# Forward pass of a mixed-attention transformer with memory and feed-forward layers

A Trainium2 kernel in Tile, and a series of changes to it. Each change is traced through the code, then its result is given.

The kernel keeps 512 tokens by 1024 features in `self.x` and runs attention and feed-forward layers over them, with weight products made from high and low F32R parts by `mm3`. `Sched` is a model of the engines that runs at build time: each generator asks for tokens, futures and engine time, and emits its instruction when its request is chosen, so the emission order is the program order. All large working tiles share the tag "s" with 37 buffers and all matmul outputs share eight PSUM banks. Except for the tile `row` in `t5_rows`, a task draws a token for a slot or bank before it uses one and returns it by `put` only after it has emitted the last access. Tile adds the semaphores that make each reader wait for its writer.

## The inputs

The reference program's inputs, by name, type and shape:

~~~text
x: float32 [1, 512, 1024]
mem: float32 [1, 256, 1024]
w_in_a: float32 [1, 1024, 1536]
sink_a: float32 [1, 12]
w_in_b: float32 [1, 1024, 2560]
rpb_b: float32 [1, 12, 15, 31]
t5_table: float32 [32, 12]
w_mem_kv: float32 [2, 1024, 512]
w_out: float32 [2, 1024, 1024]
w_gu: float32 [2, 1024, 5632]
w_down: float32 [2, 2816, 1024]
norm_mix_pre: float32 [2, 1024]
norm_mix_post: float32 [2, 1024]
norm_mem: float32 [2, 1024]
norm_ffn_pre: float32 [2, 1024]
norm_ffn_post: float32 [2, 1024]
norm_mix_g_2: float32 [1, 1024]
w_in_2: float32 [1, 1024, 5888]
b_gate_2: float32 [1, 2048]
w_up_dil_2: float32 [1, 256, 1024]
w_up_sb_2: float32 [1, 512, 1024]
w_out_2: float32 [1, 1024, 1024]
norm_mlp_g_2: float32 [1, 1024]
w_mlp_in_2: float32 [1, 1024, 4096]
w_mlp_out_2: float32 [1, 4096, 1024]
norm_final_g_2: float32 [1024]
~~~

## The kernel

This version passes the check below. Parts that the changes do not touch are left out, as marked.

~~~python
import math
from contextlib import ExitStack
import numpy as np
import concourse.bass as bass
import concourse.tile as tile
from concourse import mybir
from concourse._compat import with_exitstack
F32 = mybir.dt.float32
F32R = mybir.dt.float32r
BF16 = mybir.dt.bfloat16
I32 = mybir.dt.int32
AF = mybir.ActivationFunctionType
ALU = mybir.AluOpType
AX = mybir.AxisListType
PSUM = bass.MemoryType.PSUM
S = 512
D = 1024
P = 128
HD = 64
NKT = D // P
NTB = S // P
D_FF = 2816
D_FF_2 = 4096
EPS = 1e-6
NEG = -1e30
CAPS = dict(raw=2, w=8, q=2, k=4, p=5, pT=3, h=3, gain=2, f0=2, tmp=3, act=16, jit=8, bias=4, y=2,
            proj=3, S=4, tr=2, o=2)
DIL = (1, 4, 16)
CUBE = math.sqrt(0.375)
def _f(t):
    return t.bitcast(F32)
class Fut:
    def __init__(self):
        self.t, self.val = None, None
    def set(self, t, val=None):
        self.t, self.val = t, val
class Sched:
    LAT = {"PE": 0.24, "DVE": 0.2, "ACT": 0.16, "POOL": 0.2, "SP": 0.0}
    YIELD = {"DVE": 0.1, "ACT": 0.1}
    def __init__(self):
        self.t = dict.fromkeys(self.LAT, 0.0)
        self.tasks, self.seq = [], 0
        self.free, self.cap, self.used = {}, {}, {}
    def pool(self, kind, n):
        self.free[kind] = [0.0] * n
    def spawn(self, gen, prio):
        self.seq += 1
        task = [prio, self.seq, gen, None]
        self.tasks.append(task)
        self.advance(task, None)
        return task
    def advance(self, task, value):
        try:
            task[3] = task[2].send(value)
        except StopIteration:
            self.tasks.remove(task)
    def put(self, kind, t, sub=None, n=1):
        self.free[kind] += [t] * n
        if sub:
            self.used[sub] -= n
    def try_get(self, kind, sub, n):
        f = self.free[kind]
        if len(f) < n or (sub and self.used.get(sub, 0) + n > self.cap.get(sub, 99)):
            return None
        f.sort()
        r = f[n - 1]
        del f[:n]
        if sub:
            self.used[sub] = self.used.get(sub, 0) + n
        return r
    def run(self):
        while self.tasks:
            moved = True
            while moved:
                moved = False
                for task in sorted(self.tasks, key=lambda k: k[:2]):
                    rq = task[3]
                    if rq[0] == "fut" and rq[1].t is not None:
                        self.advance(task, rq[1])
                        moved = True
                    elif rq[0] == "get":
                        r = self.try_get(*rq[1:])
                        if r is not None:
                            self.advance(task, r)
                            moved = True
            if not self.tasks:
                break
            best = None
            for task in self.tasks:
                rq = task[3]
                if rq[0] != "op":
                    continue
                _, eng, ready, dur = rq
                now = self.t[eng]
                key = (max(now, ready) + self.YIELD.get(eng, 0.0) * task[0], task[0], task[1])
                if best is None or key < best[0]:
                    best = (key, task)
            if best is None:
                for t in self.tasks:
                    print("blocked", t[0], t[2].__name__, t[3], t[2].gi_frame and t[2].gi_frame.f_lineno)
                raise RuntimeError(f"stuck: free {({k: len(v) for k, v in self.free.items()})} used {self.used}")
            task = best[1]
            _, eng, ready, dur = task[3]
            fin = max(self.t[eng], ready) + dur
            self.t[eng] = fin
            self.advance(task, fin + self.LAT[eng])
def dve(n, ptr=0, fast=False):
    return 0.068 + n * (0.00052 if fast else 0.00104167) + 0.06 * ptr
def act(n, psum=True, ptr=0, acc=0):
    return n * 0.0008333 + (0.051 if psum else 0.094) + 0.093 * (ptr + acc)
MM = lambda n: max(n, 256) * 0.00041667 + 0.002
class Halves:
    def __init__(self, hi, lo):
        self.hi, self.lo = hi, lo
    def at(self, k):
        return self.hi[k // 4][:, k % 4], self.lo[k // 4][:, k % 4]
class Chunk:
    def __init__(self, name, i):
        self.name, self.i = name, i
        self.half = [Fut(), Fut()]
class Builder:
    NS = 37
    def __init__(self, tc, ctx, aps, stop=None):
        self.tc, self.nc, self.ctx, self.ap = tc, tc.nc, ctx, aps
        self.stop = stop
        self.S = Sched()
        self.ring = 0.0
    def setup(self):
        tc, nc, ctx = self.tc, self.nc, self.ctx
        pool = lambda name, **kw: ctx.enter_context(tc.tile_pool(name=name, bufs=1, **kw))
# ... lines 131 to 134 left out
        self.ident = self.const.tile([P, P], F32, name="ident")
        self.x = self.const.tile([P, NTB, D], F32, name="x")
        self.h = Halves(*[[self.const.tile([P, 4, S], F32R, name=f"h{a}{b}") for b in range(2)] for a in range(2)])
        self.sink = self.const.tile([P, 24], F32, name="sink")
        self.bg = self.const.tile([P, 16], F32, name="bgate")
        self.rc = self.const.tile([P, 4], F32, name="rc")
        self.maskb = self.const.tile([P, 3, 31], F32, name="maskb")
        self.cm = self.const.tile([P, P], F32, name="cmask")
        self.sel = self.const.tile([4, 256], F32, name="sel")
        for j, c in enumerate((4.0 * CUBE, 4.0)):
            nc.gpsimd.memset(self.rc[:, j:j + 1], c / D)
            nc.gpsimd.memset(self.rc[:, 2 + j:3 + j], c * EPS)
        sc = self.S
        sc.pool("slot", self.NS)
        sc.pool("bank", 8)
        sc.cap.update(CAPS)
        self.order = []
        self.hready = None
    def tile_slot(self, shape, dtype=F32, name="s"):
        return self.sp.tile(list(shape), dtype, tag="s", name=name, bufs=self.NS)
    def bank(self, name="b"):
        return self.psum.tile([P, S], F32, tag="b", name=name, bufs=8)
    def arrival(self, issued, kb):
        self.ring = max(self.ring, issued) + kb * 0.00283
        return self.ring + 2.3
    def gdma(self, out, in_, ready=0.0):
        fin = yield ("op", "POOL", ready, 1.04)
        self.nc.gpsimd.dma_start(out, in_)
        kb = 4
        for n in out.shape:
            kb *= n
        return self.arrival(fin - self.S.LAT["POOL"], kb / 1024)
    def bcast(self, name, i, n, out, ready=0.0):
        a = self.ap[name]
        return (yield from self.gdma(out, bass.AP(tensor=a.tensor, offset=a.offset + i * n, ap=[[0, P], [1, n]]), ready))
    def chunk(self, name, i):
        c = Chunk(name, i)
        self.order.append(c)
        return c
    def loader(self):
        nc, sc = self.nc, self.S
        for n, c in enumerate(self.order):
            r = yield ("get", "slot", "raw", 1)
            raw = self.tile_slot((P, 2, 512), name="raw")
            fin = yield ("op", "SP", r, 0.06)
            nc.sync.dma_start(raw.rearrange("p a b -> p (a b)"), self.ap[c.name][c.i])
            busy = self.arrival(fin, 512)
            rel = [0]
            for h in range(2):
                sc.spawn(self.split(c, h, raw, busy, rel), 3 if n >= 8 else 0.55)
    def split(self, c, h, raw, ready, rel):
        nc, sc = self.nc, self.S
        r = yield ("get", "slot", "w", 1)
        w = self.tile_slot((P, 2, 512), F32R, name="w")
        t = yield ("op", "ACT", max(ready, r), act(512, False))
        nc.scalar.copy(w[:, 0], raw[:, h])
        t = yield ("op", "DVE", t, dve(512))
        nc.vector.tensor_tensor(w[:, 1], raw[:, h], _f(w[:, 0]), ALU.subtract)
        rel[0] += 1
        if rel[0] == 2:
            sc.put("slot", t, "raw")
        c.half[h].set(t, w)
    def mm3(self, out, a, b, first, last):
        nc = self.nc
        (ah, al), (bh, bl) = a, b
        nc.tensor.matmul(out, ah, bh, start=first, stop=False)
        nc.tensor.matmul(out, ah, bl, start=False, stop=False)
        nc.tensor.matmul(out, al, bh, start=False, stop=last)
    def h_time(self, tbs=range(NTB)):
        t = 0.0
        for tb in tbs:
            f = yield ("fut", self.hready[tb])
            t = max(t, f.t)
        return t
    def fm(self, c, n=S, h=None, ht=None):
        sc = self.S
        if ht is None:
            ht = yield from self.h_time()
        h = h or self.h
        r = yield ("get", "bank", "proj", 1)
        ps = self.bank()
        for half in range(2):
            f = yield ("fut", c.half[half])
            w = f.val.rearrange("p a (k c) -> p a k c", k=4)
            for j in range(4):
                k = 4 * half + j
                t = yield ("op", "PE", max(r, ht, f.t), 3 * MM(n))
                hh, hl = h.at(k)
                self.mm3(ps[:, :n], (w[:, 0, j], w[:, 1, j]), (hh[:, :n], hl[:, :n]), k == 0, k == NKT - 1)
            sc.put("slot", t, "w")
        return ps, t
    def fm_first(self, cs):
        sc = self.S
        r = yield ("get", "bank", None, len(cs))
        ps = [self.bank() for _ in cs]
        fins = []
        for th in range(2):
            ht = yield from self.h_time((2 * th, 2 * th + 1))
            ts = slice(256 * th, 256 * th + 256)
            for n in range(2 * len(cs)):
                half, i = divmod(n, len(cs)) if th == 0 else (n % 2, n // 2)
                p = ps[i]
                f = yield ("fut", cs[i].half[half])
                w = f.val.rearrange("p a (k c) -> p a k c", k=4)
                for j in range(4):
                    k = 4 * half + j
                    t = yield ("op", "PE", max(r, ht, f.t), 3 * MM(256))
                    hh, hl = self.h.at(k)
                    self.mm3(p[:, ts], (w[:, 0, j], w[:, 1, j]), (hh[:, ts], hl[:, ts]), k == 0, k == NKT - 1)
                if th == 1:
                    sc.put("slot", t, "w")
                    if half == 1:
                        fins.append((p, t))
        self.S.used["proj"] = self.S.used.get("proj", 0) + len(cs)
        self.S.cap["w"] = 8
        return fins
    def vals(self, cs, blocks, outs, fut, h=None, ht=None):
        nc, sc = self.nc, self.S
        if ht is None:
            ht = yield from self.h_time()
        h = h or self.h
        ws, tw = [], 0.0
        for c in cs:
            for half in range(2):
                f = yield ("fut", c.half[half])
# ... lines 260 to 262 left out
        for b, view in enumerate(blocks):
            r = yield ("get", "bank", "proj", 1)
            ps = self.bank()
            for k in range(NKT):
                w = ws[k // 2]
                t = yield ("op", "PE", max(r, tw, ht), 3 * MM(256))
                hh, hl = h.at(k)
                self.mm3(ps[:, :256], (view(hh), view(hl)), (w[:, 0, k % 2], w[:, 1, k % 2]),
                         k == 0, k == NKT - 1)
            done = Fut()
            sc.spawn(self.evac_one(outs[b], ps[:, :256], t, "proj", done), 2)
            last.append(done)
        sc.put("slot", t, "w", 4)
        sc.spawn(self.join(last, fut), 2)
    def join(self, futs, out):
        t = 0.0
        for f in futs:
            g = yield ("fut", f)
            t = max(t, g.t)
        out.set(t, out.val)
    def pick(self, ready, n, psum=True):
        a = max(self.S.t["ACT"], ready) + act(n, psum)
        d = max(self.S.t["DVE"], ready) + dve(n, fast=not psum)
        return ("ACT", act(n, psum)) if a < d else ("DVE", dve(n, fast=not psum))
    def copy(self, eng, out, in_):
        if eng == "ACT":
            self.nc.scalar.copy(out, in_)
        else:
            self.nc.vector.tensor_copy(out, in_)
    def evac_one(self, out, ps, ready, sub, done):
        eng, d = self.pick(ready, 256)
        t = yield ("op", eng, ready, d)
        self.copy(eng, out, ps)
        self.S.put("bank", t, sub)
        done.set(t)
    def rsqrt(self, ssa, ssb, ta, tb):
        nc = self.nc
        w = self.small.tile([P, 8], F32, tag="rs", name="rs", bufs=8)
        v, r, u, z = w[:, 0:2], w[:, 2:3], w[:, 3:4], w[:, 4:5]
        t = yield ("op", "DVE", ta, 0.13)
        nc.vector.scalar_tensor_tensor(v, self.rc[:, 0:2], ssa, self.rc[:, 2:4], ALU.mult, ALU.add)
        t = yield ("op", "DVE", max(t, tb), 0.13)
        nc.vector.scalar_tensor_tensor(v, self.rc[:, 0:2], ssb, v, ALU.mult, ALU.add)
        t = yield ("op", "DVE", t, 0.07)
        nc.vector.tensor_scalar(r.bitcast(I32), w[:, 1:2].bitcast(I32), -0.5, float(0x5F3759DF - 2 ** 31),
                                ALU.mult, ALU.add)
        t = yield ("op", "DVE", t, 0.13)
        nc.vector.scalar_tensor_tensor(u, r, w[:, 0:1], r, ALU.mult, ALU.mult)
        t = yield ("op", "DVE", t, 0.07)
        nc.vector.scalar_tensor_tensor(z, u, -1.25 / CUBE, u, ALU.add, ALU.mult)
        t = yield ("op", "DVE", t, 0.07)
        nc.vector.scalar_tensor_tensor(r, z, 1.875, r, ALU.add, ALU.mult)
        t = yield ("op", "DVE", t, 0.13)
        nc.vector.scalar_tensor_tensor(u, r, w[:, 1:2], r, ALU.mult, ALU.mult)
        t = yield ("op", "DVE", t, 0.07)
        nc.vector.scalar_tensor_tensor(r, u, -3.0, r, ALU.add, ALU.mult)
        return r, t
    def sums(self):
        return self.small.tile([P, 2], F32, tag="ss", name="ss", bufs=16)
    def sumsq(self, src, ss, ready, psum):
        n = src.shape[-1]
        t = yield ("op", "ACT", ready, act(n, psum, 0, 1))
        junk = self.small.tile([P, 512], BF16, tag="junk", name="junk", bufs=1)
        self.nc.scalar.activation(junk[:, :n], src, AF.Square, accum_out=ss)
        return t
    def load_gain(self, name, i=0, at=None):
        f = Fut()
        def task():
            r = yield ("get", "slot", "gain", 1)
            g = self.tile_slot((P, D), name="gain")
            if at is None:
                t = yield from self.bcast(name, i, D, g, r)
            else:
                yield ("op", "SP", r, 0.06)
                a = self.ap[name]
                self.nc.sync.dma_start(g, bass.AP(tensor=a.tensor, offset=a.offset + i * D, ap=[[0, P], [1, D]]))
                t = self.arrival(max(r, at), 512)
            f.set(t, g)
        self.S.spawn(task(), 1 if at is None else 0.3)
        return f
    def normed(self, src, gain, ready, sums=None):
        nc = self.nc
        if sums is None:
            ss = self.sums()
            ts = []
            for a in range(2):
                t = yield from self.sumsq(src[:, 512 * a:512 * a + 512], ss[:, a:a + 1], ready, False)
                ts.append(t)
        else:
            ss, ts = sums
        a = 0 if ts[0] <= ts[1] else 1
        r, t = yield from self.rsqrt(ss[:, a:a + 1], ss[:, 1 - a:2 - a], ts[a], ts[1 - a])
        g = yield ("fut", gain)
        if isinstance(g.val, Fut):
            g = yield ("fut", g.val)
        rs = yield ("get", "slot", "h", 1)
        h = self.tile_slot((P, D), name="h")
        tr = max(t, g.t, rs)
        out = []
        for a in range(2):
            cs = slice(512 * a, 512 * a + 512)
            t = yield ("op", "DVE", tr, dve(512, 1))
            nc.vector.scalar_tensor_tensor(h[:, cs], src[:, cs], r, g.val[:, cs], ALU.mult, ALU.mult)
            out.append(t)
        return h, out
    def spread(self, h, tb, out, ready, grid=False, sub="h"):
        nc, sc = self.nc, self.S
        ends = 0.0
        for half in range(2):
            rb = yield ("get", "bank", "tr", 1)
            ps = self.bank("ht")
            t = yield ("op", "PE", max(ready[half], rb), 0.44)
            for j in range(4):
                k = 4 * half + j
                nc.tensor.transpose(ps[:, j * P:(j + 1) * P], h[:, k * P:(k + 1) * P], self.ident)
            if half == 1 and sub:
                sc.put("slot", t, sub)
            hh, hl = out.hi[half], out.lo[half]
            if grid:
                src = ps.rearrange("p (k r c) -> p k r c", k=4, r=2)
                view = lambda z: z.rearrange("p k (c r) -> p k r c", r=8)[:, :, 2 * tb:2 * tb + 2]
            else:
                src = ps.rearrange("p (k t) -> p k t", k=4)
                view = lambda z: z[:, :, tb * P:(tb + 1) * P]
            t = yield ("op", "ACT", t, act(512))
            nc.scalar.copy(view(hh), src)
            t = yield ("op", "DVE", t, dve(512))
            nc.vector.tensor_tensor(view(hl), src, _f(view(hh)), ALU.subtract)
            sc.put("bank", t, "tr")
            ends = max(ends, t)
        return ends
    def norm_block(self, tb, gain, ready, fut, grid=False, sums=None):
        h, t = yield from self.normed(self.x[:, tb], gain, ready, sums)
        t = yield from self.spread(h, tb, self.h, t, grid)
        fut.set(t)
    def new_h(self):
        self.hready = [Fut() for _ in range(NTB)]
        return self.hready
    def out_product(self, cs, nk, act_of, post, nxt, tail=8):
        nc, sc = self.nc, self.S
        npair = nk // 2
        tail = min(tail, nk)
        f0 = None
        ssa = [self.sums() for _ in range(NTB)]
        if post is not None:
            yield ("get", "slot", "f0", 2)
            f0 = [self.tile_slot((P, 2, 512), name="f0") for _ in range(2)]
        first = [Fut() for _ in range(NTB)]
        for half in range(2):
            rb = yield ("get", "bank", None, NTB)
            acc = [self.bank("acc") for _ in range(NTB)]
            held = []
            for k in range(nk):
                if half == 1 and k >= nk - tail:
                    sc.cap["w"] = 16
                fa = yield ("fut", act_of(k, half))
# ... lines 419 to 437 left out
    def out_mm(self, acc, item, tb, nk):
        k, w, (ah, al, _), ready = item
        ts = slice(tb * P, (tb + 1) * P)
        t = yield ("op", "PE", ready, 3 * MM(512))
        self.mm3(acc, (ah[:, ts], al[:, ts]), (w[:, 0], w[:, 1]), k == 0, k == nk - 1)
        return t
    def first_half(self, tb, acc, ready, f0, ss, post, done):
        nc, sc = self.nc, self.S
        if f0 is None:
# ... lines 447 to 459 left out
    def sum_task(self, src, ss, ready, done):
        t = yield from self.sumsq(src, ss, ready, False)
        done.set(t)
    def second_half(self, tb, acc, ready, f0, ss, first, post, nxt):
        nc, sc = self.nc, self.S
        x = self.x[:, tb]
# ... lines 466 to 498 left out
        yield from nxt(tb, ta, (ss, [ts[a].t for a in range(2)]))
    def to_norm(self, name, i, grid=False, at=None):
        g = self.load_gain(name, i, at)
        futs = self.new_h()
        def nxt(tb, t, sums=None):
            yield from self.norm_block(tb, g, t, futs[tb], grid, sums)
            if tb == NTB - 1:
                self.S.put("slot", self.S.t["DVE"], "gain")
        return nxt
# ... lines 508 to 542 left out
    def pair_scores(self, q, kk, qv, kv, n, ready):
        nc = self.nc
        k, kl = kk
        r = yield ("get", "bank", "S", 2)
        views = [self.bank("s")[:, :n] for _ in range(2)]
        t = yield ("op", "PE", max(r, ready), 4 * MM(n))
        for j in range(2):
            nc.tensor.matmul(views[j], qv(q[:, j]), kv(k[:, j]), start=True, stop=False)
        for j in range(2):
            a = slice(64 * j, 64 * j + 64)
            nc.tensor.matmul(views[j], qv(q[a, j]), kv(kl[a]), start=False, stop=True)
        return views, t
# ... lines 555 to 590 left out
    def pv_pair(self, oT, cols, pTs, chunks, vals, ready):
        nc = self.nc
        t = yield ("op", "PE", ready, 0.27 * len(chunks))
        for c, (_, m) in enumerate(chunks):
            for j in range(2):
                nc.tensor.matmul(oT[64 * j:64 * j + 64, cols], vals(c, j), pTs[j][:m, c],
                                 start=c == 0, stop=c == len(chunks) - 1)
        self.S.put("slot", t, "pT")
        return t
    def soft_unit(self, s, ready, n, bias=None, view=lambda z: z, sink=None, divide=True, st=None):
# ... lines 601 to 604 left out
        if st is None:
            own = self.small.tile([P, 8], F32, tag="st", name="st", bufs=16)
# ... lines 607 to 618 left out
        for j in range(2):
# ... lines 620 to 630 left out
            if sink:
                t = yield ("op", "ACT", tb[j], 0.19)
                nc.scalar.activation(own[:, 4 + j:5 + j], sink(j)[1], AF.Exp, bias=nm)
                te.append(t)
        t = max(te)
# ... lines 636 to 645 left out
    def o_split(self, ps, o, ready, fut, perm=lambda z: z, sub="o"):
        nc, sc = self.nc, self.S
        hi, lo = o[:, 0], o[:, 1]
        t = yield ("op", "ACT", ready, act(512))
        nc.scalar.copy(perm(hi), ps)
        t = yield ("op", "DVE", t, dve(512))
        nc.vector.tensor_tensor(perm(lo), ps, _f(perm(hi)), ALU.subtract)
        if sub:
            sc.put("bank", t, sub)
        fut.set(t, (hi, lo, lambda z: sc.put("slot", z)))
    def pair(self, unit, units, fq, fk, fv, ofut, freek, perm=None, more=()):
        sc = self.S
# ... lines 658 to 661 left out
        for f in more:
            b = yield ("fut", f)
            ready = max(ready, b.t)
        rb = yield ("get", "bank", "o", 1)
        oT = self.bank("o")
        done = [Fut() for _ in range(units)]
        for i in range(units):
            sc.spawn(unit(i, q.val, k.val, oT, max(ready, rb), done[i]), 2 + 0.001 * self.npair)
        self.npair += 1
        t = 0.0
# ... lines 672 to 675 left out
        freek(t)
        if isinstance(ofut, Fut):
            yield from self.pair_end(oT, t, ofut, perm)
        else:
            yield from ofut(oT, t)
    def pair_end(self, oT, t, ofut, perm):
        yield ("get", "slot", None, 1)
        o = self.tile_slot((P, 2, S), F32R, name="o")
        if perm is None:
            yield from self.o_split(oT, o, t, ofut)
        else:
            yield from self.o_split(oT.rearrange("p (c r) -> p c r", r=8), o, t, ofut, perm)
    def memory_jobs(self, i, ck, cv):
        nc, sc = self.nc, self.S
        fk, fv = [Fut(), Fut()], Fut()
        hf = [Fut(), Fut()]
        hold, g = {}, Fut()
        def block(tb):
            r = yield ("get", "slot", "h", 1)
            m = self.tile_slot((P, D), name="m")
            t = yield ("op", "SP", r, 0.06)
            nc.sync.dma_start(m, self.ap["mem"][tb * P:(tb + 1) * P])
            ready = self.arrival(t, 512)
            if tb == 1:
                g.set(0.0, self.load_gain("norm_mem", i, at=t))
            h, t = yield from self.normed(m, g, ready)
            sc.put("slot", t[1], "h")
            t = yield from self.spread(h, tb, hold["m"], t)
            hf[tb].set(t)
            if tb == 1:
                sc.put("slot", t, "gain")
        def start(prio):
            yield ("get", "slot", None, 4)
            hold["m"] = Halves(*[[self.tile_slot((P, 4, 256), F32R, name="mh") for _ in range(2)] for _ in range(2)])
            for tb in range(2):
                sc.spawn(block(tb), prio + 0.01 * tb)
        def jobs():
            t = 0.0
            for f in hf:
                z = yield ("fut", f)
                t = max(t, z.t)
            for j in range(2):
                ps, tp = yield from self.fm(ck[j], 256, hold["m"], t)
                sc.spawn(self.k_out(ps, 256, tp, fk[j], "mk"), 2)
            yield ("get", "slot", "mv", 1)
            fv.val = self.tile_slot((P, 2, 256), name="mv")
            yield from self.vals(cv, [lambda z, b=b: z[:, b * P:(b + 1) * P] for b in range(2)],
                                 [fv.val[:, b] for b in range(2)], fv, hold["m"], t)
            sc.put("slot", sc.t["PE"], None, 4)
            sc.cap["w"] = 8
        return start, jobs, fk, fv
    def mem_unit(self, v, pr):
        def unit(i, q, kk, oT, ready, done):
            qs = slice(i * P, (i + 1) * P)
            s, t = yield from self.pair_scores(q, kk, lambda z: z[:, qs], lambda z: z[:, :256], 256, ready)
            p, t = yield from self.soft_unit(s, t, 256)
            chunks = [(0, P), (P, P)]
            pT, t = yield from self.transposed(p, chunks, t)
            t = yield from self.pv_pair(oT, qs, pT, chunks,
                                        lambda c, j: v[:, c, (2 * pr + j) * 64:(2 * pr + j) * 64 + 64], t)
            done.set(t)
        return unit
    def t5_rows(self, fut):
        nc, sc = self.nc, self.S
        r = yield ("get", "slot", "p", 1)
        w = self.tile_slot((33, 2, S), name="t5")
        tab, oh = w[:, 0, :12], w[:, 1]
        yield ("op", "POOL", r, 0.06)
        nc.gpsimd.memset(tab, NEG)
        t = yield from self.gdma(oh, self.ap["t5_hot"], r)
        t2 = yield from self.gdma(tab[:32], self.ap["t5_table"], r)
        rb = yield ("get", "bank", None, 1)
        ps = self.bank()
        t = yield ("op", "PE", max(t, t2, rb) + 8, 0.86)
        nc.tensor.matmul(ps[:12], tab, oh, start=True, stop=True)
        row = self.tile_slot((12, S), name="row")
        t = yield ("op", "DVE", t, dve(S))
        nc.vector.tensor_copy(row, ps[:12])
        sc.put("bank", t)
        dr = self.tc.dram_tile([12, S], F32, name="t5rows")
        t = yield from self.gdma(dr, row, t)
        sc.put("slot", t, "p")
        fut.set(t, dr)
    def bias_a(self, rows, heads, fut):
        f = yield ("fut", rows)
        r = yield ("get", "slot", "bias", 1)
        b = self.tile_slot((P, 2, 384), name="bias")
        for j, h in enumerate(heads):
            t = yield from self.gdma(b[:, j], bass.AP(tensor=f.val.tensor, offset=f.val.offset + h * S,
                                                      ap=[[1, P], [1, 384]]), max(f.t, r))
        fut.set(t, b)
    def layer_a(self, pl):
        nc, sc = self.nc, self.S
        rows = Fut()
        sc.spawn(self.t5_rows(rows), 1.5)
        fsink = Fut()
        def sinks():
            t = yield from self.bcast("sink_a", 0, 12, self.sink[:, :12])
            t = yield ("op", "DVE", t + 8, 0.08)
            nc.vector.tensor_scalar(self.sink[:, 12:], self.sink[:, :12], -1.0, None, ALU.mult)
            fsink.set(t)
        sc.spawn(sinks(), 1)
        _, mjobs, mk, mv = self.memory[0]
        yield from mjobs()
        fk, fv = [Fut(), Fut()], Fut()
        ofut = [Fut() for _ in range(8)]
        left = [3, 3]
        def freek(kvp):
            def f(t):
                left[kvp] -= 1
                if left[kvp] == 0:
                    sc.put("slot", t, "k", 2)
            return f
        def unit_of(pr, fb):
            kvp, g = divmod(pr, 3)
            heads = [6 * kvp + g, 6 * kvp + 3 + g]
            def unit(i, q, kk, oT, ready, done):
# ... lines 793 to 800 left out
                chunks = [(c * P, P) for c in range(n // P)]
                pT, t = yield from self.transposed(p, chunks, t)
                t = yield from self.pv_pair(
                    oT, qs, pT, chunks,
                    lambda c, j: fv.val[:, k0 // P + c, (2 * kvp + j) * 64:(2 * kvp + j) * 64 + 64], t)
                done.set(t)
            return unit
        def kjob(j, z=None):
            ps, t = z or (yield from self.fm(pl["k"][j]))
            sc.spawn(self.k_out(ps, S, t, fk[j]), 1.2)
        def qjob(pr, z=None):
            fq, fb = Fut(), Fut()
            heads = [6 * (pr // 3) + pr % 3, 6 * (pr // 3) + 3 + pr % 3]
            sc.spawn(self.bias_a(rows, heads, fb), 1.5)
            ps, t = z or (yield from self.fm(pl["q"][pr]))
            sc.spawn(self.q_out(ps, t, fq), 1.2)
            def fin(t):
                freek(pr // 3)(t)
                sc.put("slot", t, "bias")
            sc.spawn(self.pair(unit_of(pr, fb), NTB, fq, fk[pr // 3], fv, ofut[pr], fin, more=(fb, fsink)), 2)
        first = yield from self.fm_first(pl["k"][:1] + pl["q"][:3])
        yield from kjob(0, first[0])
# ... lines 823 to 834 left out
    def when(self, futs, f):
        t = 0.0
        for z in futs:
            g = yield ("fut", z)
            t = max(t, g.t)
        f(t)
    def mem_pairs(self, cs, mk, mv, ofut, perm=None):
        sc = self.S
        for pr in range(2):
            fq = Fut()
            ps, t = yield from self.fm(cs[pr])
            sc.spawn(self.q_out(ps, t, fq), 1.2)
            yield ("fut", mv)
            sc.spawn(self.pair(self.mem_unit(mv.val, pr), NTB, fq, mk[pr], mv, ofut[pr],
                               lambda t: sc.put("slot", t, "mk"), perm), 2)
# ... lines 850 to 863 left out
    def layer_b(self, pl):
# ... lines 865 to 890 left out
                def vals(c, j):
                    h = 2 * (pr % 2) + j
                    sh, sl, _, m = vch[c]
                    return v[sh].val[:m, sl, 64 * h:64 * h + 64]
# ... lines 895 to 897 left out
        def shifted(g):
            r = yield ("get", "slot", None, 1)
            z = self.tile_slot((P, NTB, 256), name="vs")
            t = yield ("fut", fv[g])
            yield from self.gdma(z[:64], t.val[64:], max(r, t.t))
            t = yield from self.gdma(z[64:, :3], t.val[:64, 1:], max(r, t.t))
            fs[g].set(t + 0.5, z)
        for pr in range(6):
# ... lines 906 to 913 left out
            if pr % 2 == 0:
# ... lines 915 to 917 left out
                sc.spawn(shifted(g), 1.2)
            def fin(t):
                sc.put("slot", t, "k", 2)
                sc.put("slot", t, "bias", 2)
# ... lines 922 to 950 left out
        def room(j):
            if j % 2 == 0:
                yield ("get", "slot", None, 1)
                slots.append(self.tile_slot((P, 2, S), name="act"))
# ... lines 955 to 979 left out
        def splits():
            yield from splitter(0)
            yield from splitter(1)
        sc.spawn(splits(), 1.4)
        yield from self.out_product(co, nf, lambda k, half: jit[k, half], post(), nxt())
    def dil_order(self, d):
        if d == 1:
            return ([lambda z, b=b: z[:, b * P:(b + 1) * P] for b in range(NTB)], lambda z: z, lambda z: z)
        un = lambda z: z.rearrange("p (i r) -> p r i", r=4)
        return ([lambda z, b=b: un(z)[:, b] for b in range(NTB)], un, lambda z: z.rearrange("p (r i) -> p r i", r=4))
    def dilated(self, pl, ofut):
# ... lines 991 to 995 left out
        for g, d in enumerate(DIL):
# ... lines 997 to 1000 left out
            def load_bias(fb=fb, nb=nb, b0=b0):
                r = yield ("get", "slot", "bias", 1)
                b = self.tile_slot((P, 4, nb), name="dbias")
                t = yield from self.gdma(b, self.ap["bias_dil"][:, b0:b0 + 4 * nb].rearrange("p (h n) -> p h n", h=4), r)
                fb.set(t + 0.5, b)
            sc.spawn(load_bias(), 1.5)
            st = self.small.tile([P, 2, NTB, 4], F32, tag=f"dst{g}", name="dst")
# ... lines 1008 to 1103 left out
        def tt(out, a, b, op, t):
            t = yield ("op", "DVE", t, dve(S))
            nv.tensor_tensor(out, a, b, op)
            return t
# ... lines 1108 to 1207 left out
        def gate(j, br, ps, ready, r):
            t = yield ("op", "ACT", max(ready, r), act(S, True, 1))
            nc.scalar.activation(gts[j][:, br], ps, AF.Sigmoid, bias=self.bg[:, 8 * br + j:8 * br + j + 1])
            sc.put("bank", t, "proj")
            gf[j][br].set(t)
# ... lines 1213 to 1260 left out
    def dump(self):
        for tb in range(NTB):
            yield ("op", "SP", self.S.t["DVE"] + 1, 0.1)
            self.nc.sync.dma_start(self.ap["out"][tb * P:(tb + 1) * P], self.x[:, tb])
# ... lines 1265 to 1319 left out
    def stream(self):
# ... lines 1321 to 1335 left out
        def consts():
            for o, n in ((self.maskb, "mask_b"), (self.cm, "mask_sb"), (self.sel, "sel"), (self.bg, "b_gate_2")):
                yield from self.gdma(o, self.ap[n], 30.0)
# ... lines 1339 to 1363 left out
        if self.stop == "mix2":
            yield from self.h_time()
            return (yield from self.dump())
        def fin():
            g = self.load_gain("norm_final_g_2")
            def nxt(tb, t, sums):
                h, ts = yield from self.normed(self.x[:, tb], g, t, sums)
                for a in range(2):
                    cs = slice(512 * a, 512 * a + 512)
                    t = yield ("op", "SP", ts[a], 0.06)
                    nc.sync.dma_start(self.ap["out"][tb * P:(tb + 1) * P, cs], h[:, cs])
                sc.put("slot", t, "h")
            return nxt
        yield from self.ffn(p["in"], p["mo"], D_FF_2 // P, False, lambda: None, fin)
    def twice(self, futs):
        n = [0] * len(futs)
        out = {}
        def get(k, half):
            if (k, half) not in out:
                f = Fut()
                out[k, half] = f
                def task():
                    z = yield ("fut", futs[k])
                    def done(t):
                        n[k] += 1
                        if n[k] == 2:
                            self.S.put("slot", t)
                    f.set(z.t, (z.val[0], z.val[1], done))
                self.S.spawn(task(), 0)
            return out[k, half]
        return get
    def build(self):
        with self.tc.manual_schedule():
            self.setup()
            self.pl = self.plan()
            self.S.spawn(self.stream(), 5)
            self.S.run()
def _cols(w, tiles):
    w = w[:, tiles].reshape(NKT, P, -1, P)
    return w.transpose(2, 1, 0, 3).reshape(-1, P, 1024)
def _rows(w, ncols):
    kper = 1024 // ncols
    k, c = w.shape
    w = w.reshape(k // (P * kper), kper, P, c // ncols, ncols)
    return w.transpose(3, 0, 2, 1, 4).reshape(-1, P, 1024)
def _t5_hot():
    rel = 255 - np.arange(512)
    n = -rel
    half, exact = 16, 8
    ret = np.where(n < 0, half, 0)
    n = np.abs(n)
    edges = np.array([8, 12, 16, 23, 32, 46, 64, 91])
    large = exact + np.searchsorted(edges, n, side="right") - 1
    large = np.minimum(large, half - 1)
    bucket = ret + np.where(n < exact, n, large)
    hot = np.zeros((33, 512), np.float32)
    far = np.abs(rel) > 128
    hot[bucket[~far], np.arange(512)[~far]] = 1.0
    hot[32, far] = 1.0
    return hot
def _mask_b():
    m = np.full((16, 8, 3, 8, 31), NEG, np.float32)
    for a in range(16):
        for v, lo in enumerate((a, max(a, 8), min(a, 8))):
            m[a, :, v, :, 15 - lo:31 - lo] = 0.0
    return m[:, :, :, 0].reshape(P, 3, 31)
def _bias_dil():
    slopes = np.exp2(np.float32(-8.0) * np.arange(1, 13, dtype=np.float32) / np.float32(12))
    out = []
    q = np.arange(P)[:, None]
    steps = q + 128 - np.arange(256)[None]
    ok = (steps >= 0) & (steps <= 128)
    for h in range(4):
        out.append(np.where(ok, -slopes[h] * steps.astype(np.float32), np.float32(NEG)))
    steps = q - np.arange(P)[None]
    for h in range(4, 8):
        out.append(np.where(steps >= 0, -slopes[h] * (steps * 4).astype(np.float32), np.float32(NEG)))
    same = steps % 4 == 0
    for h in range(8, 12):
        out.append(np.where((steps >= 0) & same, -slopes[h] * (steps * 4).astype(np.float32), np.float32(NEG)))
    return np.concatenate(out, axis=1).astype(np.float32)
def _layout(inp):
    i = {k: np.asarray(v) for k, v in inp.items()}
    a = {"x": i["x"][0], "mem": i["mem"][0]}
    hc = lambda h: list(range(64 * h, 64 * h + 64))
    wa = i["w_in_a"][0]
    qa = [c for kv in range(2) for g in range(3) for h in (6 * kv + g, 6 * kv + 3 + g) for c in hc(h)]
    a["w_in_a"] = np.concatenate([
        _cols(wa, list(range(768, 1024))), _rows(wa[:, 1024:1280], 256),
        _cols(wa, qa), _cols(wa, list(range(1280, 1536)))])
    wb = i["w_in_b"][0]
    a["w_in_b"] = np.concatenate([
        _cols(wb, slice(0, 1536)), _rows(wb[:, 1536:2304], 256), _cols(wb, slice(2304, 2560))])
    a["w_mem_kv"] = np.concatenate([
        b for l in range(2) for b in (_cols(i["w_mem_kv"][l], slice(0, 256)), _rows(i["w_mem_kv"][l][:, 256:], 256))])
    order = qa + list(range(768, 1024))
    a["w_out0"] = _rows(i["w_out"][0][order], 512)
    a["w_out1"] = _rows(i["w_out"][1], 512)
    gu = np.concatenate([np.arange(h * D_FF + P * j, h * D_FF + P * j + P) for j in range(D_FF // P) for h in range(2)])
    for l in range(2):
        a[f"w_gu{l}"] = _cols(i["w_gu"][l], gu)
        a[f"w_down{l}"] = _rows(i["w_down"][l], 512)
    w2 = i["w_in_2"][0]
    a["w_in_2"] = np.concatenate([
        _cols(w2, slice(0, 1536)), _rows(w2[:, 1536:2304], 256), _cols(w2, slice(2304, 3328)),
        _rows(w2[:, 3328:3840], 256), _cols(w2, slice(3840, 5888))])
    a["w_up_dil_2"] = _rows(i["w_up_dil_2"][0], 512)
    a["w_up_sb_2"] = _rows(i["w_up_sb_2"][0], 256)
    a["w_out_2"] = _rows(i["w_out_2"][0], 512)
    a["w_mlp_in_2"] = _cols(i["w_mlp_in_2"][0], slice(0, D_FF_2))
    a["w_mlp_out_2"] = _rows(i["w_mlp_out_2"][0], 512)
    a["b_gate_2"] = i["b_gate_2"][0].reshape(16, P).T
    r = i["rpb_b"][0, :, ::-1, ::-1].reshape(-1)
    a["rpb_rev"] = np.concatenate([np.zeros(8, r.dtype), r, np.zeros(8, r.dtype)])
    for n in ("norm_mix_pre", "norm_mix_post", "norm_mem", "norm_ffn_pre", "norm_ffn_post",
              "norm_mix_g_2", "norm_mlp_g_2", "norm_final_g_2", "sink_a", "t5_table"):
        a[n] = i[n]
    a["ident"] = np.eye(P, dtype=np.float32)
    a["t5_hot"] = _t5_hot()
    a["mask_b"] = _mask_b()
    a["bias_dil"] = _bias_dil()
    a["mask_sb"] = np.where(np.arange(P)[None] < np.arange(P)[:, None], 0.0, NEG).astype(np.float32)
    sel = np.zeros((4, 256), np.float32)
    for h in range(4):
        sel[h, 64 * h:64 * h + 64] = 1.0
    a["sel"] = sel
    return {k: np.ascontiguousarray(v) for k, v in a.items()}
@with_exitstack
def tile_kernel(ctx: ExitStack, tc: tile.TileContext, aps, stop=None):
    Builder(tc, ctx, aps, stop).build()
def kernel(**inputs):
# ... lines 1495 to 1498 left out
    for name, a in _layout(inputs).items():
        arrays[f"in_{name}_dram"] = a
        aps[name] = nc.dram_tensor(f"in_{name}_dram", a.shape, mybir.dt.from_np(a.dtype), kind="ExternalInput").ap()
    aps["out"] = nc.dram_tensor("out_0_dram", (S, D), F32, kind="ExternalOutput").ap()
# ... lines 1503 to 1507 left out
~~~

## The check

Each version is built for the chip and then run in the instruction-level simulator with its race detector on. The run must end, and the outputs must be finite and agree with the reference within bounds. A version can fail by a data race (a PSUM bank conflict among them), a semaphore race, a deadlock, NaN or inf, wrong values, a read of memory that it has not written, or a refusal by the build. The simulator fills memory that was never written with NaN and refuses most reads of bytes that still belong to an earlier tile. Tile gives a tile its slot at its first write; tiles of one tag take their slots in the order in which the code first writes them, while other ready work may be reordered; a deadlock over slots is found when the kernel is built.

## Change 1, to the kernel above

This one passes the check and is taken as given; a later change starts from it.

~~~diff
--- before.py
+++ after.py
@@ -23,8 +23,15 @@
 D_FF_2 = 4096
 EPS = 1e-6
 NEG = -1e30
-CAPS = dict(raw=2, w=8, q=2, k=4, p=5, pT=3, h=3, gain=2, f0=2, tmp=3, act=16, jit=8, bias=4, y=2,
+CAPS = dict(raw=2, w=8, q=2, k=4, p=3, pT=3, h=3, gain=2, f0=2, tmp=3, act=16, jit=8, bias=4, y=2,
             proj=3, S=4, tr=2, o=2)
+RATE = 1.45 / 512
+LATENCY = 2.3
+T5 = 8.0
+PA = 1
+MB = 0.01
+EARLY = 8
+EPRI = 0.55
 DIL = (1, 4, 16)
 CUBE = math.sqrt(0.375)
 def _f(t):
@@ -35,7 +42,8 @@
     def set(self, t, val=None):
         self.t, self.val = t, val
 class Sched:
-    LAT = {"PE": 0.24, "DVE": 0.2, "ACT": 0.16, "POOL": 0.2, "SP": 0.0}
+    LAT = {"PE": 0.27, "DVE": 0.2, "ACT": 0.16, "POOL": 0.2, "SP": 0.0}
+    OWN = 0.2
     YIELD = {"DVE": 0.1, "ACT": 0.1}
     def __init__(self):
         self.t = dict.fromkeys(self.LAT, 0.0)
@@ -103,7 +111,7 @@
             _, eng, ready, dur = task[3]
             fin = max(self.t[eng], ready) + dur
             self.t[eng] = fin
-            self.advance(task, fin + self.LAT[eng])
+            self.advance(task, fin + (self.OWN if dur < 0.2 and eng == "DVE" else self.LAT[eng]))
 def dve(n, ptr=0, fast=False):
     return 0.068 + n * (0.00052 if fast else 0.00104167) + 0.06 * ptr
 def act(n, psum=True, ptr=0, acc=0):
@@ -155,8 +163,8 @@
     def bank(self, name="b"):
         return self.psum.tile([P, S], F32, tag="b", name=name, bufs=8)
     def arrival(self, issued, kb):
-        self.ring = max(self.ring, issued) + kb * 0.00283
-        return self.ring + 2.3
+        self.ring = max(self.ring, issued) + kb * RATE
+        return self.ring + LATENCY
     def gdma(self, out, in_, ready=0.0):
         fin = yield ("op", "POOL", ready, 1.04)
         self.nc.gpsimd.dma_start(out, in_)
@@ -708,7 +716,7 @@
             yield ("get", "slot", None, 4)
             hold["m"] = Halves(*[[self.tile_slot((P, 4, 256), F32R, name="mh") for _ in range(2)] for _ in range(2)])
             for tb in range(2):
-                sc.spawn(block(tb), prio + 0.01 * tb)
+                sc.spawn(block(tb), prio + MB * tb)
         def jobs():
             t = 0.0
             for f in hf:
@@ -771,7 +779,7 @@
         fsink = Fut()
         def sinks():
             t = yield from self.bcast("sink_a", 0, 12, self.sink[:, :12])
-            t = yield ("op", "DVE", t + 8, 0.08)
+            t = yield ("op", "DVE", t + T5, 0.08)
             nc.vector.tensor_scalar(self.sink[:, 12:], self.sink[:, :12], -1.0, None, ALU.mult)
             fsink.set(t)
         sc.spawn(sinks(), 1)
~~~

## Change 2, on top of change 1

~~~diff
--- before.py
+++ after.py
@@ -189,7 +189,7 @@
             busy = self.arrival(fin, 512)
             rel = [0]
             for h in range(2):
-                sc.spawn(self.split(c, h, raw, busy, rel), 3 if n >= 8 else 0.55)
+                sc.spawn(self.split(c, h, raw, busy, rel), 3 if n >= EARLY else EPRI)
     def split(self, c, h, raw, ready, rel):
         nc, sc = self.nc, self.S
         r = yield ("get", "slot", "w", 1)
@@ -239,20 +239,19 @@
         for th in range(2):
             ht = yield from self.h_time((2 * th, 2 * th + 1))
             ts = slice(256 * th, 256 * th + 256)
-            for n in range(2 * len(cs)):
-                half, i = divmod(n, len(cs)) if th == 0 else (n % 2, n // 2)
-                p = ps[i]
-                f = yield ("fut", cs[i].half[half])
-                w = f.val.rearrange("p a (k c) -> p a k c", k=4)
-                for j in range(4):
-                    k = 4 * half + j
-                    t = yield ("op", "PE", max(r, ht, f.t), 3 * MM(256))
-                    hh, hl = self.h.at(k)
-                    self.mm3(p[:, ts], (w[:, 0, j], w[:, 1, j]), (hh[:, ts], hl[:, ts]), k == 0, k == NKT - 1)
+            for c, p in zip(cs, ps):
+                for half in range(2):
+                    f = yield ("fut", c.half[half])
+                    w = f.val.rearrange("p a (k c) -> p a k c", k=4)
+                    for j in range(4):
+                        k = 4 * half + j
+                        t = yield ("op", "PE", max(r, ht, f.t), 3 * MM(256))
+                        hh, hl = self.h.at(k)
+                        self.mm3(p[:, ts], (w[:, 0, j], w[:, 1, j]), (hh[:, ts], hl[:, ts]), k == 0, k == NKT - 1)
+                    if th == 1:
+                        sc.put("slot", t, "w")
                 if th == 1:
-                    sc.put("slot", t, "w")
-                    if half == 1:
-                        fins.append((p, t))
+                    fins.append((p, t))
         self.S.used["proj"] = self.S.used.get("proj", 0) + len(cs)
         self.S.cap["w"] = 8
         return fins
~~~

This change makes `fm_first` finish both weight halves of one chunk before the next in its first token pass, and names two split parameters. Two things are to be checked: whether all "w" tiles of `cs` can be held together until their last read in the second pass, and whether each bank's `k` steps remain one unbroken accumulation group per token half.

`layer_a` calls `self.fm_first(pl["k"][:1] + pl["q"][:3])`, four chunks, and `split` draws one "w" token per half, so eight tiles. The only `sc.put("slot", t, "w")` here stands under `if th == 1`, so all eight are held together, as in the version it starts from, and `w=8` grants eight. The second pass of that version already went chunk by chunk through `n % 2, n // 2`, so the returns keep their order, each after the last `mm3` on its half.

Every chunk has its own bank `p`. Per pass it receives `k` 0 to 7 in ascending order, 24 matmuls into `p[:, ts]`, with `start` on the first and `stop` on the last. The Trainium skill's page on PSUM says that a starting matmul clears the written-bits of the whole 2 KiB bank but not its data. The second pass starts after all 24 matmuls of the first half, so it cuts no open sum, and the finished columns keep their values.

Verdict: it passes the check.

Result: the version passed the check.

## Change 3, on top of change 2

~~~diff
--- before.py
+++ after.py
@@ -23,13 +23,10 @@
 D_FF_2 = 4096
 EPS = 1e-6
 NEG = -1e30
-CAPS = dict(raw=2, w=8, q=2, k=4, p=3, pT=3, h=3, gain=2, f0=2, tmp=3, act=16, jit=8, bias=4, y=2,
-            proj=3, S=4, tr=2, o=2)
 RATE = 1.45 / 512
 LATENCY = 2.3
 T5 = 8.0
 PA = 1
-MB = 0.01
 EARLY = 8
 EPRI = 0.55
 DIL = (1, 4, 16)
@@ -155,7 +152,8 @@
         sc = self.S
         sc.pool("slot", self.NS)
         sc.pool("bank", 8)
-        sc.cap.update(CAPS)
+        sc.cap.update(raw=2, w=8, q=2, k=4, p=3, pT=3, h=3, gain=2, f0=2, tmp=3, act=16, jit=8, bias=4, y=2,
+                      proj=3, S=4, tr=2, o=2)
         self.order = []
         self.hready = None
     def tile_slot(self, shape, dtype=F32, name="s"):
@@ -360,8 +358,6 @@
         a = 0 if ts[0] <= ts[1] else 1
         r, t = yield from self.rsqrt(ss[:, a:a + 1], ss[:, 1 - a:2 - a], ts[a], ts[1 - a])
         g = yield ("fut", gain)
-        if isinstance(g.val, Fut):
-            g = yield ("fut", g.val)
         rs = yield ("get", "slot", "h", 1)
         h = self.tile_slot((P, D), name="h")
         tr = max(t, g.t, rs)
@@ -696,16 +692,16 @@
         nc, sc = self.nc, self.S
         fk, fv = [Fut(), Fut()], Fut()
         hf = [Fut(), Fut()]
-        hold, g = {}, Fut()
+        hold = {}
         def block(tb):
             r = yield ("get", "slot", "h", 1)
             m = self.tile_slot((P, D), name="m")
             t = yield ("op", "SP", r, 0.06)
             nc.sync.dma_start(m, self.ap["mem"][tb * P:(tb + 1) * P])
             ready = self.arrival(t, 512)
-            if tb == 1:
-                g.set(0.0, self.load_gain("norm_mem", i, at=t))
-            h, t = yield from self.normed(m, g, ready)
+            if tb == 0:
+                hold["g"] = self.load_gain("norm_mem", i, at=t)
+            h, t = yield from self.normed(m, hold["g"], ready)
             sc.put("slot", t[1], "h")
             t = yield from self.spread(h, tb, hold["m"], t)
             hf[tb].set(t)
@@ -715,7 +711,7 @@
             yield ("get", "slot", None, 4)
             hold["m"] = Halves(*[[self.tile_slot((P, 4, 256), F32R, name="mh") for _ in range(2)] for _ in range(2)])
             for tb in range(2):
-                sc.spawn(block(tb), prio + MB * tb)
+                sc.spawn(block(tb), prio + 0.01 * tb)
         def jobs():
             t = 0.0
             for f in hf:
@@ -751,9 +747,10 @@
         nc.gpsimd.memset(tab, NEG)
         t = yield from self.gdma(oh, self.ap["t5_hot"], r)
         t2 = yield from self.gdma(tab[:32], self.ap["t5_table"], r)
+        t2 += T5
         rb = yield ("get", "bank", None, 1)
         ps = self.bank()
-        t = yield ("op", "PE", max(t, t2, rb) + 8, 0.86)
+        t = yield ("op", "PE", max(t, t2, rb), 0.86)
         nc.tensor.matmul(ps[:12], tab, oh, start=True, stop=True)
         row = self.tile_slot((12, S), name="row")
         t = yield ("op", "DVE", t, dve(S))
~~~

This change inlines the caps, starts the `norm_mem` gain load in `block(0)` through `hold["g"]`, and moves the T5 delay onto `t2`. Two things are to be checked: whether `block(0)` sets `hold["g"]` and emits its gain reads before `block(1)` needs it and returns the "gain" token, and whether the new order gives every "s" tile a slot without a circular wait.

`start` spawns `block(0)` before `block(1)`, with the smaller priority number. `run` serves their "h" requests in that order, and `f.sort()` hands `block(0)` the earliest free token. The step that emits its `m` DMA also executes `hold["g"] = self.load_gain("norm_mem", i, at=t)`, so the key exists when `block(1)` passes its own SP step. Both then post the same operations in `normed`. `block(0)` has the earlier `arrival` and the smaller number, so it asks for its `h` first. The two `m` tiles and that `h` fill the cap of three, so its two gain reads are emitted before `block(1)` gets an `h`. The "gain" token returns only after `block(1)` has finished `spread`.

`setup` makes 37 tokens for 37 slots. The gain, `m` and `h` tiles are written after a token is taken, and each `put` follows the tile's last emitted read. A first write therefore waits only on instructions emitted earlier, and no circle forms. `t2 += T5` shifts a modelled time. `row` takes no token, but its first write follows the matmul that last reads `w`, whose token is still out.

Verdict: it passes the check.

Result: the version passed the check.

## Change 4, on top of change 2

~~~diff
--- before.py
+++ after.py
@@ -23,13 +23,10 @@
 D_FF_2 = 4096
 EPS = 1e-6
 NEG = -1e30
-CAPS = dict(raw=2, w=8, q=2, k=4, p=3, pT=3, h=3, gain=2, f0=2, tmp=3, act=16, jit=8, bias=4, y=2,
-            proj=3, S=4, tr=2, o=2)
 RATE = 1.45 / 512
 LATENCY = 2.3
 T5 = 8.0
 PA = 1
-MB = 0.01
 EARLY = 8
 EPRI = 0.55
 DIL = (1, 4, 16)
@@ -155,7 +152,8 @@
         sc = self.S
         sc.pool("slot", self.NS)
         sc.pool("bank", 8)
-        sc.cap.update(CAPS)
+        sc.cap.update(raw=2, w=8, q=2, k=4, p=3, pT=3, h=3, gain=2, f0=2, tmp=3, act=16, jit=8, bias=4, y=2,
+                      proj=3, S=4, tr=2, o=2)
         self.order = []
         self.hready = None
     def tile_slot(self, shape, dtype=F32, name="s"):
@@ -360,8 +358,6 @@
         a = 0 if ts[0] <= ts[1] else 1
         r, t = yield from self.rsqrt(ss[:, a:a + 1], ss[:, 1 - a:2 - a], ts[a], ts[1 - a])
         g = yield ("fut", gain)
-        if isinstance(g.val, Fut):
-            g = yield ("fut", g.val)
         rs = yield ("get", "slot", "h", 1)
         h = self.tile_slot((P, D), name="h")
         tr = max(t, g.t, rs)
@@ -696,16 +692,16 @@
         nc, sc = self.nc, self.S
         fk, fv = [Fut(), Fut()], Fut()
         hf = [Fut(), Fut()]
-        hold, g = {}, Fut()
+        hold = {}
         def block(tb):
             r = yield ("get", "slot", "h", 1)
             m = self.tile_slot((P, D), name="m")
             t = yield ("op", "SP", r, 0.06)
             nc.sync.dma_start(m, self.ap["mem"][tb * P:(tb + 1) * P])
             ready = self.arrival(t, 512)
-            if tb == 1:
-                g.set(0.0, self.load_gain("norm_mem", i, at=t))
-            h, t = yield from self.normed(m, g, ready)
+            if tb == 0:
+                hold["g"] = self.load_gain("norm_mem", i, at=t)
+            h, t = yield from self.normed(m, hold["g"], ready)
             sc.put("slot", t[1], "h")
             t = yield from self.spread(h, tb, hold["m"], t)
             hf[tb].set(t)
@@ -715,7 +711,7 @@
             yield ("get", "slot", None, 4)
             hold["m"] = Halves(*[[self.tile_slot((P, 4, 256), F32R, name="mh") for _ in range(2)] for _ in range(2)])
             for tb in range(2):
-                sc.spawn(block(tb), prio + MB * tb)
+                sc.spawn(block(tb), prio + 0.01 * tb)
         def jobs():
             t = 0.0
             for f in hf:
@@ -778,7 +774,7 @@
         fsink = Fut()
         def sinks():
             t = yield from self.bcast("sink_a", 0, 12, self.sink[:, :12])
-            t = yield ("op", "DVE", t + T5, 0.08)
+            t = yield ("op", "DVE", t + 8, 0.08)
             nc.vector.tensor_scalar(self.sink[:, 12:], self.sink[:, :12], -1.0, None, ALU.mult)
             fsink.set(t)
         sc.spawn(sinks(), 1)
~~~

This change inlines the caps and two constants and starts the `norm_mem` gain load in `block(0)`, shared through `hold["g"]` without a nested future. Two things are to be checked: whether the gain's earlier place in the SP queue leaves every "s" tile's first write free of a circular wait, and whether `block(0)` sets `hold["g"]` before `block(1)` reads it.

`load_gain` with `at` set asks for a "gain" token, then for SP, and only then emits its DMA, so a wait for the token puts nothing into the SP queue. The token is one of 37 for 37 slots, and each printed `put` runs after the old tile's last access was emitted. The gain's first write therefore waits on earlier instructions alone, wherever it stands among the `m` loads. While the gain is awaited, the two `m` tiles hold two of the three "h" tokens. `normed` asks for its `h` only after the gain future, and `spread` returns it, so the third token keeps circulating.

`block(0)` is spawned first with the smaller priority number, and its "h" request is served first with the earliest token. The step that emits its DMA sets `hold["g"]` before the next yield. `block(1)` reads the key after its own, later SP step. The value is the future of `load_gain` itself, as in `norm_block`, so one wait in `normed` yields the tile. The inlined constants equal 0.01 and 8.

Verdict: it passes the check.

Result: the version passed the check.

## Change 5, on top of change 2

~~~diff
--- before.py
+++ after.py
@@ -23,13 +23,10 @@
 D_FF_2 = 4096
 EPS = 1e-6
 NEG = -1e30
-CAPS = dict(raw=2, w=8, q=2, k=4, p=3, pT=3, h=3, gain=2, f0=2, tmp=3, act=16, jit=8, bias=4, y=2,
-            proj=3, S=4, tr=2, o=2)
 RATE = 1.45 / 512
 LATENCY = 2.3
 T5 = 8.0
 PA = 1
-MB = 0.01
 EARLY = 8
 EPRI = 0.55
 DIL = (1, 4, 16)
@@ -155,7 +152,8 @@
         sc = self.S
         sc.pool("slot", self.NS)
         sc.pool("bank", 8)
-        sc.cap.update(CAPS)
+        sc.cap.update(raw=2, w=8, q=2, k=4, p=3, pT=3, h=3, gain=2, f0=2, tmp=3, act=16, jit=8, bias=4, y=2,
+                      proj=3, S=4, tr=2, o=2)
         self.order = []
         self.hready = None
     def tile_slot(self, shape, dtype=F32, name="s"):
@@ -360,8 +358,6 @@
         a = 0 if ts[0] <= ts[1] else 1
         r, t = yield from self.rsqrt(ss[:, a:a + 1], ss[:, 1 - a:2 - a], ts[a], ts[1 - a])
         g = yield ("fut", gain)
-        if isinstance(g.val, Fut):
-            g = yield ("fut", g.val)
         rs = yield ("get", "slot", "h", 1)
         h = self.tile_slot((P, D), name="h")
         tr = max(t, g.t, rs)
@@ -703,9 +699,9 @@
             t = yield ("op", "SP", r, 0.06)
             nc.sync.dma_start(m, self.ap["mem"][tb * P:(tb + 1) * P])
             ready = self.arrival(t, 512)
-            if tb == 1:
-                g.set(0.0, self.load_gain("norm_mem", i, at=t))
-            h, t = yield from self.normed(m, g, ready)
+            if tb == 0:
+                hold["g"] = self.load_gain("norm_mem", i, at=t)
+            h, t = yield from self.normed(m, hold["g"], ready)
             sc.put("slot", t[1], "h")
             t = yield from self.spread(h, tb, hold["m"], t)
             hf[tb].set(t)
@@ -715,7 +711,7 @@
             yield ("get", "slot", None, 4)
             hold["m"] = Halves(*[[self.tile_slot((P, 4, 256), F32R, name="mh") for _ in range(2)] for _ in range(2)])
             for tb in range(2):
-                sc.spawn(block(tb), prio + MB * tb)
+                sc.spawn(block(tb), prio + 0.01 * tb)
         def jobs():
             t = 0.0
             for f in hf:
@@ -751,9 +747,10 @@
         nc.gpsimd.memset(tab, NEG)
         t = yield from self.gdma(oh, self.ap["t5_hot"], r)
         t2 = yield from self.gdma(tab[:32], self.ap["t5_table"], r)
+        t2 += T5
         rb = yield ("get", "bank", None, 1)
         ps = self.bank()
-        t = yield ("op", "PE", max(t, t2, rb) + 8, 0.86)
+        t = yield ("op", "PE", max(t, t2, rb), 0.86)
         nc.tensor.matmul(ps[:12], tab, oh, start=True, stop=True)
         row = self.tile_slot((12, S), name="row")
         t = yield ("op", "DVE", t, dve(S))
~~~

This change inlines the caps, loads the `norm_mem` gain from `block(0)` through `hold["g"]` while leaving `g` declared, and adds the T5 delay to `t2` only. Two things are to be checked: whether the emitted order gives every "s" tile a slot without a circular wait, and whether `block(0)` emits its gain reads before `block(1)` returns the "gain" token.

`sc.pool("slot", self.NS)` creates 37 tokens, and the tag "s" has 37 buffers. In `load_gain`, `block` and `normed` the token precedes the tile, and its return follows the last emitted read. `row` is the exception: it is first written by the `tensor_copy` of `ps`, after the matmul that reads `tab` and `oh` for the last time, while the "p" token of `w` is still out. At each such first write one slot depends only on instructions already emitted, so no circle forms in any order. `t2 += T5` alters a modelled ready time.

The gain is read by the two `scalar_tensor_tensor` calls at the end of `normed`. `block(0)` is served first for "h", loads its `m` first, and has the earlier `arrival` and the smaller priority number, so it asks for its `h` first. The two `m` tiles and that `h` fill the cap of three, so `block(1)` gets its own `h` after those two reads are emitted. The "gain" token goes back after `block(1)` has run `normed` and `spread`, behind all four reads. The `g` left in `hold, g = {}, Fut()` is awaited by neither block.

Verdict: it passes the check.

Result: the version passed the check.

## Change 6, to the kernel above

~~~diff
--- before.py
+++ after.py
@@ -1425,7 +1425,7 @@
     m = np.full((16, 8, 3, 8, 31), NEG, np.float32)
     for a in range(16):
         for v, lo in enumerate((a, max(a, 8), min(a, 8))):
-            m[a, :, v, :, 15 - lo:31 - lo] = 0.0
+            m[a, :, v, :, lo:lo + 16] = 0.0
     return m[:, :, :, 0].reshape(P, 3, 31)
 def _bias_dil():
     slopes = np.exp2(np.float32(-8.0) * np.arange(1, 13, dtype=np.float32) / np.float32(12))
@@ -1438,9 +1438,9 @@
     steps = q - np.arange(P)[None]
     for h in range(4, 8):
         out.append(np.where(steps >= 0, -slopes[h] * (steps * 4).astype(np.float32), np.float32(NEG)))
-    same = steps % 4 == 0
+    same = (q // 32) == (np.arange(P)[None] // 32)
     for h in range(8, 12):
-        out.append(np.where((steps >= 0) & same, -slopes[h] * (steps * 4).astype(np.float32), np.float32(NEG)))
+        out.append(np.where((steps >= 0) & same, -slopes[h] * (steps * 16).astype(np.float32), np.float32(NEG)))
     return np.concatenate(out, axis=1).astype(np.float32)
 def _layout(inp):
     i = {k: np.asarray(v) for k, v in inp.items()}
~~~

This change shifts the zeroed columns in `_mask_b` and gives heads 8 to 11 in `_bias_dil` a block-of-32 mask with a step factor of 16. Two things are to be checked: whether that mask and scale match the token distances under `dil_order`'s layout for dilation 16, and whether the zeroed columns match the offsets stored in the reversed `rpb_rev`.

`dil_order` returns for both 4 and 16 the view `z.rearrange("p (i r) -> p r i", r=4)`, so index `i` of block `r` is token `4 * i + r`, and `steps` indices are `4 * steps` tokens apart. Dilation 16 admits every fourth index. The new `same` admits the block of 32 instead: query 33 and key 32, 4 tokens apart, are admitted, while query 32 and key 28, 16 tokens apart, get `NEG`. Query 127 should see keys 3, 7 and so on to 127. It sees 96 to 127, of which 8 are right. Query 4 and key 0, 16 tokens apart, are charged for 64. `load_bias` brings this table in, so heads 8 to 11 attend to wrong tokens.

`rpb_rev` is stored with `::-1` on both axes, so rising columns run from high key columns to low. A 16-wide window at `lo` of 31 ascending columns lies there at `15 - lo:31 - lo`. `lo:lo + 16` is its mirror: for `a = 0` it opens 0 to 15 in place of 15 to 30. This second fault reaches the same compared output.

Verdict: it gives wrong values.

Result: the version gave wrong values.

~~~text
output 0 (1, 512, 1024): relative error 8.313e-01 (under 2e-2 is asked for); farthest at (0, 275, 479): 5.827996730804443 for -7.946147918701172
~~~
